# A change to a kernel

A Trainium2 kernel in Tile for eight cores. Each change is traced through the code before it is run; then its result is given, and at the end why.

## The inputs

From the reference program:

~~~python
D_MODEL = 1024
BATCH = 1
SEQ = 512
DEPTH = 1
D_MIX = D_MODEL
D_POOL = D_MIX // 2
D_CONV = D_MIX - D_POOL
POOL_WINDOWS = (2, 4, 8, 16)
N_POOL_GROUPS = len(POOL_WINDOWS)
POOL_GROUP_DIM = D_POOL // N_POOL_GROUPS
N_CONV_HEADS = 8
CONV_WIDTH = 3
D_IN_PROJ = D_POOL + 3 * D_CONV
N_EXPERTS = 32
TOP_K = 4
D_FF = D_MODEL
SWIGLU_LIMIT = 7.0
SWIGLU_ALPHA = 1.702
EXPERT_BLOCK = 128
PLE_DIM = 256
DEEPNORM_ALPHA = (2.0 * DEPTH) ** 0.25
DEEPNORM_BETA = (8.0 * DEPTH) ** -0.25
LN_EPS = 1e-5
kernel_name = "hybrid_pool_shortconv_moe_deepnorm"
_first_inputs = setup_float32
_narrow_inputs = setup_float32
~~~

The reference program's inputs, by name, type and shape, before any split over the cores:

~~~text
x: bfloat16 [1, 512, 1024]
p: bfloat16 [1, 1, 512, 256]
w_in: bfloat16 [1, 1024, 2048]
pool_mix: bfloat16 [1, 4, 128, 128]
pool_scale: bfloat16 [1, 512]
conv_w: bfloat16 [1, 3, 512]
w_out: bfloat16 [1, 1024, 1024]
ln1_g: bfloat16 [1, 1024]
ln1_b: bfloat16 [1, 1024]
router_w: bfloat16 [1, 1024, 32]
router_b: bfloat16 [1, 32]
w_gate_up: bfloat16 [1, 32, 1024, 2048]
b_gate_up: bfloat16 [1, 32, 2048]
w_down: bfloat16 [1, 32, 1024, 1024]
b_down: bfloat16 [1, 32, 1024]
ln2_g: bfloat16 [1, 1024]
ln2_b: bfloat16 [1, 1024]
ple_proj: bfloat16 [1, 256, 1024]
ple_gate_w: bfloat16 [1, 1024, 1024]
ple_gate_b: bfloat16 [1, 1024]
ln3_g: bfloat16 [1, 1024]
ln3_b: bfloat16 [1, 1024]
~~~

## The kernel

This version passes the check below.

~~~python
import numpy as np
import ml_dtypes
import concourse.bass as bass
import concourse.tile as tile
from concourse import mybir
BF = mybir.dt.bfloat16
F32 = mybir.dt.float32
ALU = mybir.AluOpType
ACTF = mybir.ActivationFunctionType
PSUM = bass.MemoryType.PSUM
SYNC = mybir.DependencyInfo(mybir.DependencyClass.Sync, mybir.DependencyReason.DATA)
AX = ("core_a", "core_b", "hbm")
ALPHA = 2.0 ** 0.25
S = 96
NE = 4
EPS = 1e-5
DEPTH = 5
NBX = 511 // S
def input_shard_spec():
    return {
        "w_gate_up": (None, AX, None, None),
        "b_gate_up": (None, AX, None),
        "w_down": (None, AX, None, None),
        "b_down": (None, AX, None),
    }
def _tables():
    bf = ml_dtypes.bfloat16
    ident = np.eye(128)
    t = np.arange(128)
    upper = (t[:, None] < t[None, :]).astype(np.float64)
    ones = np.ones((128, 128))
    sel = np.zeros((128, 4, 64))
    for p in range(128):
        for n in range(4):
            sel[p, n, n * 16 + p % 16] = 1.0
    avg = np.zeros((128, 128))
    for p in range(128):
        avg[p, p % 64] = 1.0 / 1024
        avg[p, p % 64 + 64] = 1.0 / 1024
    iota = np.broadcast_to(np.arange(S), (128, S))
    sel1 = np.zeros((128, 2, 64))
    for p in range(128):
        for n in range(2):
            sel1[p, n, (2 * (p // 16 % 2) + n) * 16 + p % 16] = 1.0
    base = np.concatenate([upper, ones, sel.reshape(128, 256), avg, iota, sel1.reshape(128, 128), ident], axis=1)
    pms = np.zeros((8, 128, 514))
    for r in range(8):
        w = (2, 4, 8, 16)[r // 2]
        first = r % 2 == 0
        pm = np.zeros((128, 4, 128))
        for tt in range(128):
            cnt = min(tt + 1, w)
            for k in range(w):
                if tt - k >= 0:
                    pm[tt - k, 0, tt] += 1.0 / (cnt if first else w)
                    pm[tt - k, 1, tt] += 1.0 / w
                else:
                    pm[tt - k + 128, 2, tt] += 1.0 / w
                    if not first:
                        pm[tt - k + 16, 3, tt] += 1.0 / w
            pm[tt, 0, tt] -= 1.0
            pm[tt, 1, tt] -= 1.0
        pms[r, :, 0:512] = pm.reshape(128, 512)
        pms[r, :, 512:514] = 0.0 if first else 1.0
    return base.astype(bf), pms.astype(bf)
def kernel(tc, ins, outs):
    nc = tc.nc
    out = outs[0]
    cb_np, pm_np = _tables()
    cb_d = nc.inline_tensor(cb_np, name="cst_bf")
    pm_d = nc.inline_tensor(pm_np, name="cst_pool")
    x = ins["x"][0]
    w_in = ins["w_in"][0]
    w_out = ins["w_out"][0]
    wgu = ins["w_gate_up"][0]
    wdn = ins["w_down"][0]
    G8 = [list(range(8))]
    from contextlib import ExitStack
    with ExitStack() as st:
        wp = st.enter_context(tc.tile_pool(name="wring", bufs=12))
        cp = st.enter_context(tc.tile_pool(name="const", bufs=1))
        pp = st.enter_context(tc.tile_pool(name="psum", bufs=2, space=PSUM))
        recv1 = cp.tile([128, 2, 1024], BF, name="recv1")
        x1 = cp.tile([128, 2, 4, 512], BF, name="x1")
        gall = cp.tile([128, 4, 32], F32, name="gall")
        recv2 = cp.tile([128, 4, 1024], BF, name="recv2")
        every = cp.tile([128, 4, 1024], BF, name="every")
        cc = st.enter_context(tc.collective(
            replica_groups=G8, shared_outs=[recv1[:], x1[:], gall[:], recv2[:], every[:]], sems=11))
        sem = cc.sems
        pid = nc.partition_id()
        g = pid // 2
        chain, gate = [], []
        def wdma(o, i):
            d = nc.sync.dma_start(out=o, in_=i)
            if len(chain) >= DEPTH:
                tc.add_manual_dep(d.ins, chain[-DEPTH].ins.name, SYNC, reason="throttle")
            chain.append(d)
            if gate:
                after(d, gate.pop(0))
            return d
        def after(i, *pre):
            for p_ in pre:
                tc.add_manual_dep(i.ins, p_.ins.name, SYNC, reason="order")
            return i
        stA = ExitStack()
        ap_ = stA.enter_context(tc.tile_pool(name="phaseA", bufs=1))
        tok = pid % 2
        xb = ap_.tile([128, 2, 1024], BF, name="xb")
        x_v = x.rearrange("(b n p) d -> b p n d", b=2, p=128)[bass.ds(tok, 1)].squeeze(0)
        NCB = 896 + S
        cb = cp.tile([128, NCB], BF, name="cb")
        xh = ap_.tile([16, 1024], BF, name="xh")
        rw = ap_.tile([128, 8, 32], BF, name="rw")
        nc.scalar.dma_start(out=cb[:], in_=cb_d[:, :])
        nc.scalar.dma_start(out=xh[:], in_=x[240:256, :])
        for n in range(2):
            nc.sync.dma_start(out=xb[:, n], in_=x_v[:, n])
        w_in_v = w_in.rearrange("(k p) (s c) -> p k s c", p=128, s=4)
        wi = {}
        for s_ in (0, 2, 3, 1):
            wi[s_] = ap_.tile([128, 8, 128], BF, name=f"wi{s_}")
            nc.sync.dma_start(out=wi[s_][:], in_=w_in_v[:, :, s_, bass.ds(g * 128, 128)])
        pm = ap_.tile([128, 514], BF, name="pm")
        nc.scalar.dma_start(out=pm[:], in_=pm_d[bass.ds(pid, 1), :, :].squeeze(0))
        ident = cb[:, 768 + S:896 + S]
        upper = cb[:, 0:128]
        ones = cb[:, 128:256]
        vec1 = ap_.tile([4, 128], BF, name="vec1")
        nc.gpsimd.dma_start(out=vec1[0:3, :], in_=ins["conv_w"][0][:, bass.ds(g * 128, 128)])
        nc.gpsimd.dma_start(out=vec1[3:4, :], in_=ins["pool_scale"][:, bass.ds(g * 128, 128)])
        pmix = ap_.tile([128, 128], BF, name="pmix")
        nc.gpsimd.dma_start(out=pmix[:], in_=ins["pool_mix"][0].rearrange("g c d -> (g c) d")[bass.ds(g * 128, 128), :])
        wo_p = ap_.tile([128, 1024], BF, name="wo_p")
        nc.sync.dma_start(out=wo_p[:], in_=w_out[bass.ds(g * 128, 128), :])
        wo_c = ap_.tile([128, 1024], BF, name="wo_c")
        nc.sync.dma_start(out=wo_c[:], in_=w_out[bass.ds(g * 128 + 512, 128), :])
        nc.sync.dma_start(out=rw[:], in_=ins["router_w"][0].rearrange("(k p) e -> p k e", p=128))
        vec = ap_.tile([112, 128], BF, name="vec")
        lnp = ("ln1_g", "ln1_b", "ln2_g", "ln2_b", "ln3_g", "ln3_b")
        for i, nm in enumerate(lnp[:2]):
            nc.gpsimd.dma_start(out=vec[64 + 8 * i:72 + 8 * i, :], in_=ins[nm][0].rearrange("(k c) -> k c", c=128))
        rb = ap_.tile([1, 32], BF, name="rb")
        nc.gpsimd.dma_start(out=rb[:], in_=ins["router_b"][:, :])
        xo = cp.tile([128, 512], BF, name="xo")
        xo_v = x.rearrange("(n r j) d -> r n j d", n=4, r=8)
        for hh in range(2):
            nc.gpsimd.dma_start(out=xo[64 * hh:64 * hh + 64, :], in_=xo_v[bass.ds(pid, 1), :, :, 512 * hh:512 * hh + 512].squeeze(0))
        nc.scalar.dma_start(out=vec[0:64, :], in_=ins["b_gate_up"][0].rearrange("e (f c) -> (e f) c", c=128))
        for i, nm in enumerate(lnp[2:], 2):
            nc.scalar.dma_start(out=vec[64 + 8 * i:72 + 8 * i, :], in_=ins[nm][0].rearrange("(k c) -> k c", c=128))
        gu_t, dn_t = {}, {}
        def load_gu(e, c):
            src = wgu[e].rearrange("(k p) (u f) -> p k u f", p=128, u=2)
            t = wp.tile([128, 8, 2, 256], BF, name="wch", tag="wch")
            gu_t[e, c] = t
            for u in range(2):
                for q in range(2):
                    yield wdma(t[:, 4 * q:4 * q + 4, u, :], src[:, 4 * q:4 * q + 4, u, 256 * c:256 * c + 256])
        def load_dn(e, d):
            src = wdn[e].rearrange("(f p) d -> p f d", p=128)
            t = wp.tile([128, 8, 512], BF, name="wch", tag="wch")
            dn_t[e, d] = t
            for q in range(4):
                yield wdma(t[:, 2 * q:2 * q + 2, :], src[:, 2 * q:2 * q + 2, 512 * d:512 * d + 512])
        def stream():
            for e in range(2):
                for c in range(4):
                    yield from load_gu(e, c)
                for d in range(2):
                    yield from load_dn(e, d)
        feed = stream()
        def pieces(cnt, *pre):
            gate[:] = pre * DEPTH
            for _ in range(cnt):
                next(feed, None)
        pieces(4)
        avgf = cp.tile([128, 128], F32, name="avgf")
        identf = cp.tile([128, 128], F32, name="identf")
        onesf = cp.tile([128, 64], F32, name="onesf")
        iota = cp.tile([128, S], F32, name="iota")
        mhalf = cp.tile([128, 1], F32, name="mhalf")
        nc.gpsimd.memset(onesf[:], 1.0)
        nc.gpsimd.memset(mhalf[:], -0.5)
        nc.gpsimd.tensor_copy(identf[:], ident)
        nc.gpsimd.tensor_copy(avgf[:], cb[:, 512:640])
        nc.gpsimd.tensor_scalar(iota[:], cb[:, 640:640 + S], -2000.0, None, ALU.add)
        dumz = ap_.tile([128, 512], BF, name="dumz")
        nc.vector.memset(dumz[:], 0.0)
        wps = pp.tile([128, 512], F32, name="y", tag="y")
        for _ in range(9):
            nc.tensor.matmul(wps[:], dumz[:, 0:128], dumz[:], start=True, stop=True)
        xT = ap_.tile([128, 8, 272], BF, name="xT")
        ps = pp.tile([128, 8, 16], BF, name="y", tag="y")
        for k in range(8):
            nc.tensor.transpose(ps[:, k, :], xh[:, 128 * k:128 * k + 128], ident[0:16, 0:16])
        nc.vector.tensor_copy(xT[:, :, 0:16], ps[:])
        for n in range(2):
            for q in range(2):
                ps = pp.tile([128, 4, 128], BF, name="tp", tag=("tp", "cmb")[q])
                for k in range(4):
                    kk = 4 * q + k
                    nc.tensor.transpose(ps[:, k, :], xb[:, n, 128 * kk:128 * kk + 128], ident)
                dst = xT[:, 4 * q:4 * q + 4, 16 + 128 * n:144 + 128 * n]
                if q == 0:
                    nc.vector.tensor_copy(dst, ps[:])
                else:
                    nc.scalar.copy(dst, ps[:])
        v_ps = pp.tile([128, 3, 128], F32, name="gu", tag="gu")
        for n, (o_, c_) in enumerate(((0, 16), (16, 128), (144, 128))):
            for k in range(8):
                vlast = nc.tensor.matmul(v_ps[0:c_, n, :], xT[:, k, o_:o_ + c_], wi[0][:, k, :], start=(k == 0), stop=(k == 7))
        ps = pp.tile([128, 4], BF, name="tp", tag="tp")
        after(nc.tensor.transpose(ps[:], vec1[:], ident[0:4, 0:4]), vlast)
        vc1 = ap_.tile([128, 4], F32, name="vc1")
        nc.vector.tensor_copy(vc1[:], ps[:])
        diag = ap_.tile([128, 3, 128], BF, name="diag")
        for q in range(3):
            nc.vector.tensor_scalar(diag[:, q, :], ident, vc1[:, q:q + 1], None, ALU.mult)
        v_sb = ap_.tile([128, 3, 128], BF, name="v_sb")
        nc.scalar.copy(v_sb[0:16, 0, :], v_ps[0:16, 0, :])
        nc.scalar.copy(v_sb[:, 1:3, :], v_ps[:, 1:3, :])
        def chan(dst, w, lo, cnt):
            for k in range(8):
                nc.tensor.matmul(dst[:, 0:cnt], w[:, k, :], xT[:, k, lo:lo + cnt], start=(k == 0), stop=(k == 7))
        c_ps = pp.tile([128, 258], F32, name="y", tag="y")
        chan(c_ps, wi[2], 14, 258)
        c_sb = ap_.tile([128, 258], F32, name="c_sb")
        nc.scalar.copy(c_sb[:], c_ps[:])
        nc.vector.tensor_tensor(c_sb[:, 0:2], c_sb[:, 0:2], pm[:, 512:514], ALU.mult)
        d_ps = pp.tile([128, 2, 128], F32, name="cmb", tag="cmb")
        nc.tensor.matmul(d_ps[:, 0, :], v_sb[:, 1, :], pm[:, 0:128], start=True, stop=False)
        nc.tensor.matmul(d_ps[:, 0, :], v_sb[0:16, 0, :], pm[0:16, 384:512], start=False, stop=True)
        nc.tensor.matmul(d_ps[:, 1, :], v_sb[:, 2, :], pm[:, 128:256], start=True, stop=False)
        nc.tensor.matmul(d_ps[:, 1, :], v_sb[:, 1, :], pm[:, 256:384], start=False, stop=True)
        vv_ps = pp.tile([128, 258], F32, name="y", tag="y")
        chan(vv_ps, wi[3], 14, 258)
        dT = ap_.tile([128, 256], BF, name="dT")
        nc.scalar.copy(dT[:], d_ps[:].rearrange("c n t -> c (n t)"))
        u_sb = ap_.tile([128, 258], BF, name="u_sb")
        nc.vector.tensor_mul(u_sb[:], vv_ps[:], c_sb[:])
        cv_ps = pp.tile([128, 256], F32, name="tp", tag="tp")
        for k in range(3):
            nc.tensor.matmul(cv_ps[:], diag[:, k, :], u_sb[:, k:256 + k], start=(k == 0), stop=(k == 2))
        cv_sb = ap_.tile([128, 256], F32, name="cv_sb")
        nc.vector.tensor_copy(cv_sb[:], cv_ps[:])
        yp_ps = pp.tile([128, 256], F32, name="cmb", tag="cmb")
        nc.tensor.matmul(yp_ps[:], pmix[:], dT[:], start=True, stop=True)
        yP = ap_.tile([128, 256], BF, name="yP")
        nc.scalar.activation(yP[:], yp_ps[:], ACTF.Copy, scale=vc1[:, 3:4])
        b_ps = pp.tile([128, 256], F32, name="cmb", tag="cmb")
        chan(b_ps, wi[1], 16, 256)
        yC = ap_.tile([128, 256], BF, name="yC")
        nc.vector.tensor_mul(yC[:], b_ps[:], cv_sb[:])
        snd1 = ap_.tile([128, 2, 2, 512], BF, name="snd1")
        wo_ps = {}
        for d in range(2):
            for n in range(2):
                wo_ps[d, n] = pp.tile([128, 512], F32, name="gu", tag=("gu", "y")[n])
                nc.tensor.matmul(wo_ps[d, n][:], yP[:, 128 * n:128 * n + 128], wo_p[:, 512 * d:512 * d + 512], start=True, stop=False)
        for d in range(2):
            sl = slice(512 * d, 512 * d + 512)
            for n in range(2):
                nc.tensor.matmul(wo_ps[d, n][:], yC[:, 128 * n:128 * n + 128], wo_c[:, sl], start=False, stop=True)
                if n == 0:
                    ev0 = nc.scalar.copy(snd1[:, d, n, :], wo_ps[d, n][:])
                else:
                    ev = nc.vector.tensor_copy(snd1[:, d, n, :], wo_ps[d, n][:])
            cc.remote_dma_broadcast_einops(recv1[:, :, sl], snd1[:, d], remote_sem=sem[d], rearrange="R (S j) n f -> S (R j) n f")
            cc.wait_inc(sem[d], 16, acquire=[recv1[:, :, sl]])
        pieces(11, ev)
        ps = pp.tile([128, 80], BF, name="tp", tag="tp")
        vt_i = nc.tensor.transpose(ps[:], vec[0:80, :], ident[0:80, 0:80])
        wps = pp.tile([128, 512], F32, name="cmb", tag="cmb")
        for _ in range(3):
            after(nc.tensor.matmul(wps[:], cb[:, 0:128], cb[:, 0:512], start=True, stop=True), vt_i)
        vcol = cp.tile([128, 80], F32, name="vcol")
        nc.vector.tensor_copy(vcol[:], ps[:])
        rwg = ap_.tile([128, 8, 32], F32, name="rwg")
        nc.vector.tensor_tensor(rwg[:], rw[:], vcol[:, 64:72].unsqueeze(2).to_broadcast([128, 8, 32]), ALU.mult)
        rwb = ap_.tile([128, 8, 32], F32, name="rwb")
        nc.vector.tensor_tensor(rwb[:], rw[:], vcol[:, 72:80].unsqueeze(2).to_broadcast([128, 8, 32]), ALU.mult)
        rbf = ap_.tile([1, 32], F32, name="rbf")
        nc.vector.tensor_copy(rbf[:], rb[:])
        cps = pp.tile([64, 2, 32], F32, name="tp", tag="tp")
        for k in range(8):
            nc.tensor.matmul(cps[:, 0, :], onesf[:, 0:64], rwg[:, k, :], start=(k == 0), stop=(k == 7))
        dum = ap_.tile([64, 1], F32, name="dum")
        nc.scalar.activation(dum[:], onesf[0:64, 0:1], ACTF.Exp)
        bc = {}
        def broadcast_rows(lo_, hi_, *pre):
            for i in range(lo_, hi_):
                row_tile(i, lnp[i], *pre)
        def row_tile(i, nm, *pre):
            t = cp.tile([128, 512], BF, name="bc_" + nm)
            top = 80 if i < 2 else 112
            ps = pp.tile([128, 4, 128], F32, name="bcp", tag=("gu", "cmb")[i % 2])
            for c in range(4):
                for hh in range(2):
                    k = 64 + 8 * i + 4 * hh + c
                    after(nc.tensor.matmul(ps[64 * hh:64 * hh + 64, c, :], ident[64:top, k:k + 1].to_broadcast([top - 64, 64]), vec[64:top, :], start=True, stop=True), *pre)
            if i == 1:
                nc.vector.tensor_copy(t[:], ps[:].rearrange("p c f -> p (c f)"))
            else:
                nc.scalar.copy(t[:], ps[:].rearrange("p c f -> p (c f)"))
            bc[nm] = t
        def gather_own(recv, nn, col, nq, between=None):
            zp = pp.tile([128, 512], F32, name="cmb", tag="cmb")
            w = 512 // nq
            for hh in range(2):
                if hh and between:
                    between()
                for q in range(nq):
                    for n in range(nn):
                        zp_i = nc.tensor.matmul(zp[64 * hh:64 * hh + 64, w * q:w * q + w], cb[:, col + 64 * n:col + 64 + 64 * n],
                                                recv[:, n, 512 * hh + w * q:512 * hh + w * q + w], start=(n == 0), stop=(n == nn - 1))
            return zp, zp_i
        def zbuf(pool, nm):
            z = pool.tile([128, 513], F32, name=nm, bufs=1)
            nc.gpsimd.memset(z[:, 512:513], float(np.sqrt(512 * EPS)))
            return z
        lo, hi, full = slice(0, 256), slice(256, 512), slice(0, 512)
        def ln_half(pool, z, s2, h, a, b):
            cols = (lo, hi)[h]
            i_ = nc.vector.scalar_tensor_tensor(z[:, cols], a[:, cols], ALPHA, b[:, cols], ALU.mult, ALU.add, accum_out=s2[:, h, 0:1])
            nc.gpsimd.tensor_scalar(s2[:, h, 2:3], s2[:, h, 0:1], -1.0, None, ALU.mult)
            sq = pool.tile([128, 257], BF, name="sq", tag="sq", bufs=2)
            nc.scalar.activation(sq[:, 0:256 + h], z[:, 256 * h:256 * h + 256 + h], ACTF.Square, accum_out=s2[:, h, 1:2])
            return i_
        def ln(pool, z, s2, gb, bb, outs_):
            mp = pp.tile([128, 3], F32, name="tp", tag="tp")
            for h in range(2):
                mp_i = nc.tensor.matmul(mp[:], avgf[:], s2[:, h, :], start=(h == 0), stop=(h == 1))
            var = pool.tile([128, 1], F32, name="var", tag="var")
            nc.vector.tensor_scalar(var[:], mp[:, 0:1], mp[:, 2:3], mp[:, 1:2], ALU.mult, ALU.add)
            rstd = pool.tile([128, 1], F32, name="rstd", tag="rstd")
            nc.gpsimd.tensor_tensor(rstd[:], var[:], mhalf[:], ALU.pow)
            zg = pool.tile([128, 512], F32, name="zg", tag="zg", bufs=1)
            nc.vector.scalar_tensor_tensor(zg[:], z[:, 0:512], mp[:, 0:1], gb[:], ALU.subtract, ALU.mult)
            for o, cols in outs_:
                nc.vector.scalar_tensor_tensor(o[:, cols], zg[:, cols], rstd[:], bb[:, cols], ALU.mult, ALU.add)
            return mp, rstd, zg, mp_i
        def warm(cnt, *pre):
            wps = pp.tile([128, 512], F32, name="y", tag="y")
            for _ in range(cnt):
                after(nc.tensor.matmul(wps[:], cb[:, 0:128], cb[:, 0:512], start=True, stop=True), *pre)
        z = zbuf(ap_, "z")
        broadcast_rows(0, 2)
        zp, zp_i = gather_own(recv1, 2, 640 + S, 1)
        s2 = cp.tile([128, 2, 3], F32, name="s2a")
        for h in range(2):
            z_i = ln_half(ap_, z, s2, h, xo, zp)
        for k in range(8):
            after(nc.tensor.matmul(cps[:, 1, :], onesf[:, 0:64], rwb[:, k, :], start=(k == 0), stop=False), zp_i)
        nc.tensor.matmul(cps[:, 1, :], onesf[0:1, 0:64], rbf[:], start=False, stop=True)
        c10 = ap_.tile([64, 2, 32], F32, name="c10")
        after(nc.vector.tensor_copy(c10[:], cps[:]), z_i)
        zT = []
        for q in range(2):
            ztp = pp.tile([128, 2, 128], F32, name="y", tag="y")
            for j in range(2):
                jj = 2 * q + j
                nc.tensor.transpose(ztp[:, j, :], z[:, 128 * jj:128 * jj + 128], identf[:])
            zTq = ap_.tile([128, 2, 128], F32, name=f"zT{q}")
            zT.append(zTq)
            nc.vector.tensor_copy(zTq[:], ztp[:])
        x1b = ap_.tile([128, 512], BF, name="x1b")
        x1f = cp.tile([128, 512], F32, name="x1f")
        ms, rstd, zg, _ = ln(ap_, z, s2, bc["ln1_g"], bc["ln1_b"], [])
        lp = pp.tile([64, 32], F32, name="gu", tag="gu")
        order = [0, 1, 4, 5, 2, 3, 6, 7]
        for k in order:
            lg_i = nc.tensor.matmul(lp[:], zT[k % 4 // 2][:, k % 2, 64 * (k // 4):64 * (k // 4) + 64], rwg[:, k, :], start=(k == 0), stop=(k == 7))
        warm(11, lg_i)
        t1 = ap_.tile([64, 32], F32, name="t1")
        nc.vector.scalar_tensor_tensor(t1[:], c10[:, 0, :], ms[0:64, 2:3], lp[:], ALU.mult, ALU.add)
        lg = ap_.tile([64, 32], F32, name="lg")
        nc.vector.scalar_tensor_tensor(lg[:], t1[:], rstd[0:64, :], c10[:, 1, :], ALU.mult, ALU.add)
        mx = ap_.tile([64, 8], F32, name="mx")
        nc.vector.max(mx[:], lg[:])
        nm = ap_.tile([64, 1], F32, name="nm")
        nm_i = nc.vector.tensor_scalar(nm[:], mx[:, 0:1], -1.0, None, ALU.mult)
        ex = ap_.tile([64, 32], F32, name="ex")
        nc.scalar.activation(ex[:], lg[:], ACTF.Exp, bias=nm[:])
        dum2 = ap_.tile([64, 1], F32, name="dum2")
        nc.scalar.activation(dum2[:], ex[:, 0:1], ACTF.Sigmoid)
        after(nc.vector.scalar_tensor_tensor(x1b[:], zg[:], rstd[:], bc["ln1_b"][:], ALU.mult, ALU.add), nm_i)
        ssum = ap_.tile([64, 1], F32, name="ssum")
        exm = ap_.tile([64, 32], F32, name="exm")
        nc.vector.scalar_tensor_tensor(exm[:], lg[:], mx[:, 3:4], ex[:], ALU.is_ge, ALU.mult, accum_out=ssum[:])
        rs = ap_.tile([64, 1], F32, name="rs")
        nc.vector.reciprocal(rs[:], ssum[:])
        gown = ap_.tile([64, 32], F32, name="gown")
        gown_i = nc.vector.tensor_scalar(gown[:], exm[:], rs[:], None, ALU.mult)
        cc.remote_dma_broadcast_einops(gall[:], gown[:], remote_sem=sem[3], repeat="R (n j) f -> S (R j) n f", sizes={"n": 4})
        for h, sm in enumerate((sem[2], sem[8])):
            cc.remote_dma_broadcast_einops(x1[:, h], x1b[64 * h:64 * h + 64, :], remote_sem=sm, repeat="R (n j) f -> S (R j) n f", sizes={"n": 4})
        cc.wait_inc(sem[3], 16, acquire=[gall[:]])
        for h, sm in enumerate((sem[2], sem[8])):
            cc.wait_inc(sm, 16, acquire=[x1[:, h]])
        broadcast_rows(2, 6, gown_i)
        warm(4, gown_i)
        pieces(100, gown_i)
        vpid = nc.vector.partition_id()
        gl = cp.tile([128, 4, NE], F32, name="gl")
        nc.vector.tensor_copy(gl[:], gall[:, :, bass.ds(vpid * NE, NE)])
        ml = cp.tile([128, 4, NE], BF, name="ml")
        nc.vector.tensor_scalar(ml[:], gl[:], 0.0, None, ALU.is_gt)
        po_ps = pp.tile([128, 4, NE], F32, name="y", tag="y")
        for n in range(4):
            for i in range(n):
                nc.tensor.matmul(po_ps[:, n, :], ones, ml[:, i, :], start=(i == 0), stop=False)
            nc.tensor.matmul(po_ps[:, n, :], upper, ml[:, n, :], start=(n == 0), stop=True)
        tot_ps = pp.tile([128, NE], F32, name="gu", tag="gu")
        for n in range(4):
            po_last = nc.tensor.matmul(tot_ps[:], ones, ml[:, n, :], start=(n == 0), stop=(n == 3))
        wps = pp.tile([128, 512], F32, name="cmb", tag="cmb")
        for _ in range(5):
            after(nc.tensor.matmul(wps[:], cb[:, 0:128], cb[:, 0:512], start=True, stop=True), po_last)
        pm_ = cp.tile([128, 4, NE], F32, name="pm_")
        nc.vector.scalar_tensor_tensor(pm_[:], ml[:], -2000.0, po_ps[:], ALU.mult, ALU.add)
        Sd = cp.tile([128, NE, 4, S], BF, name="Sd")
        Gt = cp.tile([128, NE, 512], BF, name="Gt")
        def mk_Sd(dst, pos, *pre):
            after(nc.vector.tensor_tensor(dst, iota[:].unsqueeze(1).to_broadcast([128, 4, S]),
                                          pos.to_broadcast([128, 4, S]), ALU.is_equal), *pre)
        def mk_Gt(src, g_, dst, *pre):
            Sg = sp.tile([128, 4, S + 1], BF, name="Sg", tag="Sg")
            after(nc.vector.tensor_tensor(Sg[:, :, 0:S], src, g_.to_broadcast([128, 4, S]), ALU.mult), *pre)
            nc.vector.tensor_copy(Sg[:, :, S:S + 1], g_)
            ps = pp.tile([128, 4, 128], BF, name="tp", tag="tp")
            for n in range(4):
                nc.tensor.transpose(ps[0:S + 1, n, :], Sg[:, n, :], ident)
            nc.scalar.copy(dst[0:S + 1].rearrange("p (n t) -> p n t", n=4), ps[0:S + 1])
        mk_Sd(Sd[:, 0], pm_[:, :, 0:1])
        over = cp.tile([1, 2], F32, name="over")
        flag = cp.tile([1, 1], mybir.dt.int32, name="flag")
        thr = cp.tile([1, NBX], F32, name="thr")
        nc.gpsimd.tensor_scalar(thr[:], iota[0:1, 1:1 + NBX], 2000.0, float(S), ALU.add, ALU.mult)
        nc.vector.tensor_reduce(over[:, 0:1], tot_ps[0:1, :], mybir.AxisListType.X, ALU.max)
        hits = cp.tile([1, NBX], F32, name="hits")
        nc.vector.tensor_scalar(hits[:], thr[:], over[:, 0:1], 0.0, ALU.is_lt, ALU.add, accum_out=over[:, 1:2])
        nc.vector.tensor_copy(flag[:], over[:, 1:2])
        after(nc.vector.scalar_tensor_tensor(x1f[:], zg[:], rstd[:], bc["ln1_b"][:], ALU.mult, ALU.add), gown_i)
        stA.close()
        sp = st.enter_context(tc.tile_pool(name="phaseB", bufs=2, reuse_waits="tile"))
        ysb = sp.tile([128, NE, 1024], BF, name="ysb", bufs=1)
        nc.gpsimd.dma_start(out=ysb[S:S + 1, :, :], in_=ins["b_down"][:, :, :])
        pgb = cp.tile([1, 1024], BF, name="pgb")
        after(nc.gpsimd.dma_start(out=pgb[:], in_=ins["ple_gate_b"][:, :]), gown_i)
        pown = cp.tile([64, 256], BF, name="pown")
        after(nc.gpsimd.dma_start(out=pown[:], in_=ins["p"][0, 0].rearrange("(n r j) d -> r n j d", n=4, r=8)[bass.ds(pid, 1)].squeeze(0)), gown_i)
        acc = sp.tile([128, 2, 4, 512], BF, name="acc", bufs=1)
        snd2 = sp.tile([128, 4, 4, 256], BF, name="snd2", bufs=1)
        nc.gpsimd.memset(acc[:], 0.0)
        def gather(src):
            xbT = sp.tile([128, 8, S], BF, name="xbT", tag="xbT")
            for q in range(2):
                ps = pp.tile([128, 4, S], F32, name="gu", tag="gu")
                for k in range(4):
                    for n in range(4):
                        nc.tensor.matmul(ps[:, k, :], x1[:, q, n, 128 * k:128 * k + 128], src[:, n, :], start=(n == 0), stop=(n == 3))
                if q == 0:
                    nc.scalar.copy(xbT[:, 0:4, :], ps[:])
                else:
                    ev = nc.vector.tensor_copy(xbT[:, 4:8, :], ps[:])
            return xbT, ev
        def swiglu(bias, c, wt, xbT, hT, *pre):
            bias = bias[:].rearrange("p (u f) -> p u f", u=2)
            ps = pp.tile([128, 2, 2, S], F32, name="gu", tag="gu")
            for u in range(2):
                for f in range(2):
                    for k in range(8):
                        nc.tensor.matmul(ps[:, u, f, :], wt[:, k, u, 128 * f:128 * f + 128], xbT[:, k, :], start=(k == 0), stop=(k == 7))
            tb = sp.tile([128, 2, 2, S], BF, name="tb", tag="tb")
            after(nc.vector.tensor_tensor(tb[:], ps[:], bias[:, :, 2 * c:2 * c + 2].unsqueeze(3).to_broadcast([128, 2, 2, S]), ALU.add), *pre)
            gt = sp.tile([128, 2, S], BF, name="gt", tag="gt")
            nc.vector.tensor_scalar(gt[:], tb[:, 0], 7.0, None, ALU.min)
            sg = sp.tile([128, 2, S], BF, name="sg", tag="sg")
            nc.scalar.activation(sg[:], gt[:], ACTF.Sigmoid, scale=1.702)
            ut = sp.tile([128, 2, S], BF, name="ut", tag="ut")
            nc.vector.tensor_scalar(ut[:], tb[:, 1], 7.0, -7.0, ALU.min, ALU.max)
            nc.vector.tensor_mul(gt[:], gt[:], sg[:])
            return nc.vector.scalar_tensor_tensor(hT[:, 2 * c:2 * c + 2, :], ut[:], 1.0, gt[:], ALU.add, ALU.mult)
        def down(hT, wt, dst):
            ps = pp.tile([128, 512], F32, name="y", tag="y")
            for f in range(8):
                nc.tensor.matmul(ps[0:S, :], hT[:, f, :], wt[:, f, :], start=(f == 0), stop=(f == 7))
            nc.scalar.copy(dst, ps[0:S, :])
        def overflow():
            rv = nc.values_load(flag[:], min_val=0, max_val=NBX, skip_runtime_bounds_check_because="a sum of NBX comparisons")
            with tc.If(rv != 0):
                pos2 = sp.tile([128, 4, NE], F32, name="pos2", bufs=1)
                nc.vector.tensor_copy(pos2[:], pm_[:])
                with tc.For_i(0, rv, 1):
                    nc.vector.tensor_scalar(pos2[:], pos2[:], float(-S), None, ALU.add)
                    stg = snd2[:].rearrange("p d n f -> p (d n f)")
                    with tc.For_i(0, NE, 1) as e:
                        one = bass.ds(e, 1)
                        pe = sp.tile([128, 4, 1], F32, name="pe", bufs=1)
                        nc.vector.tensor_copy(pe[:], pos2[:, :, one])
                        ge = sp.tile([128, 4, 1], F32, name="ge", bufs=1)
                        nc.vector.tensor_copy(ge[:], gl[:, :, one])
                        be = sp.tile([128, 16], F32, name="be", bufs=1)
                        nc.vector.tensor_copy(be[:], vcol[:, bass.ds(16 * e, 16)])
                        Sd2 = sp.tile([128, 4, S], BF, name="Sd2", bufs=1)
                        Gt2 = sp.tile([128, 512], BF, name="Gt2", bufs=1)
                        y2 = sp.tile([128, 1024], BF, name="y2", bufs=1)
                        mk_Sd(Sd2[:], pe[:])
                        mk_Gt(Sd2[:], ge[:], Gt2)
                        xbT, _ = gather(Sd2)
                        hT = sp.tile([128, 8, S], BF, name="hT", tag="hT")
                        src = wgu[one].squeeze(0).rearrange("(k p) (u f) -> p k u f", p=128, u=2)
                        gus = stg.rearrange("p (k u f) -> p k u f", k=8, u=2)
                        for c in range(4):
                            for u in range(2):
                                nc.gpsimd.dma_start(out=gus[:, :, u, :], in_=src[:, :, u, 256 * c:256 * c + 256])
                            swiglu(be, c, gus, xbT, hT)
                        dns = stg.rearrange("p (f d) -> p f d", f=8)
                        for d in range(2):
                            nc.gpsimd.dma_start(out=dns, in_=wdn[one].squeeze(0).rearrange("(f p) d -> p f d", p=128)[:, :, 512 * d:512 * d + 512])
                            down(hT, dns, y2[0:S, 512 * d:512 * d + 512])
                            for n in range(4):
                                ps = pp.tile([128, 512], F32, name="cmb", tag="cmb")
                                nc.tensor.matmul(ps[:], Gt2[0:S, 128 * n:128 * n + 128], y2[0:S, 512 * d:512 * d + 512], start=True, stop=True)
                                nc.vector.tensor_add(acc[:, d, n, :], ps[:], acc[:, d, n, :])
        def combine(es, d, n, *pre):
            sl = slice(512 * d, 512 * d + 512)
            ps = pp.tile([128, 512], F32, name="cmb", tag="cmb")
            for i, ee in enumerate(es):
                nc.tensor.matmul(ps[:], Gt[0:S + 1, ee, 128 * n:128 * n + 128], ysb[0:S + 1, ee, sl], start=(i == 0), stop=(i == len(es) - 1))
            after(nc.vector.tensor_add(acc[:, d, n, :], ps[:], acc[:, d, n, :]), *pre)
        fin = {}
        def finish(d):
            e, wt = NE - 1, dn_t[NE - 1, d]
            tiles = {}
            for n in (0, 2):
                tiles[n] = pp.tile([128, 512], F32, name="cmb", tag="cmb")
            ps = pp.tile([128, 512], F32, name="y", tag="y")
            for f in range(8):
                fin[d, f] = nc.tensor.matmul(ps[0:S, :], hT[:, f, :], wt[:, f, :], start=(f == 0), stop=(f == 7))
                if d == 1 and f in (0, 2):
                    after(fin[d, f], fin[0, 7] if f == 0 else fin[0])
            for n in (1, 3):
                tiles[n] = pp.tile([128, 512], F32, name="gu", tag="gu")
            for q in range(2):
                lq = slice(256 * q, 256 * q + 256)
                dq = slice(512 * d + 256 * q, 512 * d + 256 * q + 256)
                if q == 0:
                    nc.scalar.copy(ysb[0:S, e, dq], ps[0:S, lq])
                else:
                    nc.vector.tensor_copy(ysb[0:S, e, dq], ps[0:S, lq])
            for q in range(2):
                lq = slice(256 * q, 256 * q + 256)
                dq = slice(512 * d + 256 * q, 512 * d + 256 * q + 256)
                for n in (0, 1, 2, 3):
                    if n % 2 == 0:
                        after(nc.tensor.matmul(tiles[n][:, lq], ident, acc[:, d, n, lq], start=True, stop=False), fin[d, 7])
                    fin[d] = nc.tensor.matmul(tiles[n][:, lq], Gt[0:S + 1, e, 128 * n:128 * n + 128], ysb[0:S + 1, e, dq], start=(n % 2 == 1), stop=True)
                for n in (0, 1, 2, 3):
                    if n % 2 == 0:
                        nc.scalar.copy(snd2[:, 2 * d + q, n, :], tiles[n][:, lq])
                    else:
                        i_ = nc.vector.tensor_add(snd2[:, 2 * d + q, n, :], tiles[n][:, lq], acc[:, d, n, lq])
                sm = sem[(4, 5, 9, 10)[2 * d + q]]
                cc.remote_dma_broadcast_einops(recv2[:, :, dq], snd2[:, 2 * d + q], remote_sem=sm, rearrange="R (S j) n f -> S (R j) n f")
                cc.wait_inc(sm, 16, acquire=[recv2[:, :, dq]])
            return i_
        cmb_i, h_i = [], []
        xbT, ev = gather(Sd[:, 0])
        for e in range(NE):
            hT = sp.tile([128, 8, S], BF, name="hT", tag="hT")
            if e < NE - 1:
                mk_Sd(Sd[:, e + 1], pm_[:, :, e + 1:e + 2], ev)
            mk_Gt(Sd[:, e], gl[:, :, e:e + 1], Gt[:, e], ev)
            for c in range(4):
                if e >= 2:
                    for i in range(2 * c, 2 * c + 2):
                        combine(((0, 1), (2,))[e - 2], i // 4, i % 4)
                h_i = [swiglu(vcol[:, 16 * e:16 * e + 16], c, gu_t[e, c], xbT, hT, *h_i)]
            if e < NE - 1:
                xbT, ev = gather(Sd[:, e + 1])
            for d in range(2):
                if e < NE - 1:
                    down(hT, dn_t[e, d], ysb[0:S, e, 512 * d:512 * d + 512])
                else:
                    cmb_i.append(finish(d))
            if e == 0:
                h_i = []
                overflow()
                for e in range(2, NE):
                    for c in range(4):
                        list(load_gu(e, c))
                    for d in range(2):
                        list(load_dn(e, d))
                plep = wp.tile([128, 2, 1024], BF, name="wch", tag="wch")
                wdma(plep[:], ins["ple_proj"][0].rearrange("(k p) d -> p k d", p=128))
        pg_t = []
        pg_v = ins["ple_gate_w"][0].rearrange("(k p) d -> p k d", p=128)
        for q in range(2):
            t = wp.tile([128, 4, 1024], BF, name="wch", tag="wch")
            pg_t.append(t)
            for kk in range(4):
                after(wdma(t[:, kk, :], pg_v[:, 4 * q + kk, :]), cmb_i[0 if q + kk == 0 else 1])
        ps = pp.tile([128, 2, 64], BF, name="tp", tag="tp")
        for k in range(2):
            after(nc.tensor.transpose(ps[:, k, :], pown[:, 128 * k:128 * k + 128], ident[0:64, 0:64]), fin[1])
        pT = cp.tile([128, 2, 64], BF, name="pT")
        nc.vector.tensor_copy(pT[:], ps[:])
        ps = pp.tile([128, 512], F32, name="gu", tag="gu")
        for k in range(2):
            for hh in range(2):
                nc.tensor.matmul(ps[64 * hh:64 * hh + 64, :], pT[:, k, :], plep[:, k, 512 * hh:512 * hh + 512], start=(k == 0), stop=(k == 1))
        ple = sp.tile([128, 512], BF, name="ple", bufs=1)
        nc.vector.tensor_copy(ple[:], ps[:])
        gps = pp.tile([128, 512], F32, name="gu", tag="gu")
        for hh in range(2):
            nc.tensor.matmul(gps[64 * hh:64 * hh + 64, :], ones[0:1, 0:64], pgb[0:1, 512 * hh:512 * hh + 512], start=True, stop=False)
        z2 = zbuf(sp, "z2")
        zp, zp_i = gather_own(recv2, 4, 256, 2, lambda: warm(6))
        warm(4, zp_i)
        s2b = sp.tile([128, 2, 3], F32, name="s2b", bufs=1)
        for h in range(2):
            ln_half(sp, z2, s2b, h, x1f, zp)
        x2b = sp.tile([128, 512], BF, name="x2b", bufs=1)
        x2f = sp.tile([128, 512], F32, name="x2f", bufs=1)
        *_, mp_i = ln(sp, z2, s2b, bc["ln2_g"], bc["ln2_b"], [(x2b, lo), (x2b, hi), (x2f, full)])
        wps = pp.tile([128, 512], F32, name="y", tag="y")
        for _ in range(6):
            after(nc.tensor.matmul(wps[:], cb[:, 0:128], cb[:, 0:512], start=True, stop=True), mp_i)
        x2T = sp.tile([128, 4, 128], BF, name="x2T", bufs=1)
        for q in range(2):
            ps = pp.tile([128, 2, 128], BF, name="tp", tag="tp")
            for j in range(2):
                jj = 2 * q + j
                nc.tensor.transpose(ps[:, j, :], x2b[:, 128 * jj:128 * jj + 128], ident)
            nc.scalar.copy(x2T[:, 2 * q:2 * q + 2, :], ps[:])
        order = [0, 1, 4, 5, 2, 3, 6, 7]
        for k in order:
            for hh in range(2):
                nc.tensor.matmul(gps[64 * hh:64 * hh + 64, :], x2T[:, k % 4, 64 * (k // 4):64 * (k // 4) + 64], pg_t[k // 4][:, k % 4, 512 * hh:512 * hh + 512], start=False, stop=(k == 7))
        sgm = sp.tile([128, 512], F32, name="sgm", bufs=1)
        w3 = zbuf(sp, "w3")
        s2c = sp.tile([128, 2, 3], F32, name="s2c", bufs=1)
        for h, cols in enumerate((lo, hi)):
            nc.scalar.activation(sgm[:, cols], gps[:, cols], ACTF.Sigmoid)
            nc.vector.tensor_mul(sgm[:, cols], sgm[:, cols], ple[:, cols])
            ln_half(sp, w3, s2c, h, x2f, sgm)
        o = sp.tile([128, 512], BF, name="o", bufs=1)
        ln(sp, w3, s2c, bc["ln3_g"], bc["ln3_b"], [(o, full)])
        o_v = out[0].rearrange("(n p) d -> p n d", p=128)
        for hh in range(2):
            sl = slice(512 * hh, 512 * hh + 512)
            cc.remote_dma_broadcast_einops(every[:, :, sl], o[64 * hh:64 * hh + 64, :], remote_sem=sem[6 + hh], repeat="R (n j) f -> S (R j) n f", sizes={"n": 4})
            cc.wait_inc(sem[6 + hh], 16, acquire=[every[:, :, sl]])
            (nc.sync, nc.scalar)[hh].dma_start(out=o_v[:, :, sl], in_=every[:, :, sl])
~~~

## The check

Each version is built for the chip and then run in the instruction-level simulator with its race detector on. The run must end, and the outputs must be finite and agree with the reference within bounds. A version can fail by a data race, a semaphore race, a deadlock, NaN or inf, wrong values, a read of memory that it has not written, or a refusal by the build. The simulator fills memory that was never written with NaN and refuses most reads of bytes that still belong to an earlier tile. Tile gives a tile its slot at its first write; tiles of one tag take their slots in the order in which the code first writes them, while other ready work may be reordered; a deadlock over slots is found when the kernel is built.

## Change 1, to the kernel above

~~~diff
--- before.py
+++ after.py
@@ -3,6 +3,8 @@
 import concourse.bass as bass
 import concourse.tile as tile
 from concourse import mybir
+from concourse.libnrt import ArmIdentity
+from concourse.kernels.custom_comms.operand import get_peer_info
 BF = mybir.dt.bfloat16
 F32 = mybir.dt.float32
 ALU = mybir.AluOpType
@@ -84,7 +86,7 @@
         x1 = cp.tile([128, 2, 4, 512], BF, name="x1")
         gall = cp.tile([128, 4, 32], F32, name="gall")
         recv2 = cp.tile([128, 4, 1024], BF, name="recv2")
-        every = cp.tile([128, 4, 1024], BF, name="every")
+        every = cp.tile([128, 8, 512], BF, name="every")
         cc = st.enter_context(tc.collective(
             replica_groups=G8, shared_outs=[recv1[:], x1[:], gall[:], recv2[:], every[:]], sems=11))
         sem = cc.sems
@@ -649,8 +651,18 @@
         o = sp.tile([128, 512], BF, name="o", bufs=1)
         ln(sp, w3, s2c, bc["ln3_g"], bc["ln3_b"], [(o, full)])
         o_v = out[0].rearrange("(n p) d -> p n d", p=128)
+        arms = [ArmIdentity(k, n=512) for k in range(512)]
+        at = {(a.node_id_4 % 2, a.logical): a.pa for a in arms}
+        for arm in tc.SwitchCoreId([mybir.EngineType.Pool], n=256):
+            rank = arm.logical % 8
+            root = at[arm.node_id_4 % 2, arm.logical - rank]
+            mask = get_peer_info(arm.pa, root).peer_dma_mask
+            cc.remote_dma(every[:, rank, :], o[:], remote_sem=sem[6], pid=root.pnc, routing_id=root.rid, dma_engine_mask=mask)
+            if rank == 0:
+                got = sum(get_peer_info(at[arm.node_id_4 % 2, arm.logical + r], root).peer_dma_mask.bit_count() for r in range(8))
+                cc.wait_inc(sem[6], got, acquire=[every[:]])
+        o_v = out[0].rearrange("(n r j) d -> n j r d", n=4, r=8)
         for hh in range(2):
-            sl = slice(512 * hh, 512 * hh + 512)
-            cc.remote_dma_broadcast_einops(every[:, :, sl], o[64 * hh:64 * hh + 64, :], remote_sem=sem[6 + hh], repeat="R (n j) f -> S (R j) n f", sizes={"n": 4})
-            cc.wait_inc(sem[6 + hh], 16, acquire=[every[:, :, sl]])
-            (nc.sync, nc.scalar)[hh].dma_start(out=o_v[:, :, sl], in_=every[:, :, sl])
+            for n in range(4):
+                p0 = 64 * hh + 16 * n
+                (nc.sync, nc.scalar)[hh].dma_start(out=o_v[n, :, :, 512 * hh:512 * hh + 512], in_=every[p0:p0 + 16, :, :])
~~~

### Trace

1. The diff, hunk by hunk.
 - Hunk 1 imports `ArmIdentity` and `get_peer_info`. It touches no memory.
 - Hunk 2 changes `every` from `[128, 4, 1024]` to `[128, 8, 512]` BF. It stays in pool `const` and in `shared_outs`, and `sems=11` is unchanged.
 - Hunk 3 adds `arms`, `at` and a `tc.SwitchCoreId` over the Pool engine. Each arm sends `o[:]` to `every[:, rank, :]` on `root`, on `sem[6]`.
 - Within it, only the arm with `rank == 0` issues `cc.wait_inc(sem[6], got, acquire=[every[:]])`.
 - The two broadcasts on `sem[6]` and `sem[7]`, and their two waits, are removed.
 - `o_v` gets a new view, and two output DMAs become eight, outside the switch.

2. Size of `every`. Before, 4 * 1024 * 2 = 8192 bytes per partition; after, 8 * 512 * 2 = 8192. Space does not move, and no other line of the kernel reads or writes `every`. This closes.

3. Layout of the output view, tried with numbers.
 - Core r loads `xo` from `x.rearrange("(n r j) d -> r n j d", n=4, r=8)`, so partition 64*hh + 16*n + j holds token 128*n + 16*r + j, columns 512*hh to 512*hh + 511. `o` keeps that arrangement.
 - The arm stores all 128 partitions in `every[:, r, :]`, shape `[128, 512]` against `o[:]` of `[128, 512]`.
 - First trip, hh=0, n=0: p0=0, `every[0:16, :, :]` is [16, 8, 512], and `o_v[0, :, :, 0:512]` is [j=16, r=8, 512].
 - Middle trip, hh=0, n=3: p0=48, partitions 48..63, tokens 384..511.
 - Last trip, hh=1, n=3: p0=112, partitions 112..127, columns 512..1023.
 - All 512 tokens and 1024 columns are covered once. On a core whose `every` is complete the values land correctly.

4. Legality of the output DMA. The SBUF side takes its partitions from dim 0, `p0:p0+16`, and later dims stay in the row: 8 * 512 elements, which is the whole row. The DRAM side steps rows. SP and ACT issue these without a cast. The Trainium skill's DMA page ties only transpose, accumulate and cast to one kind of issuer, and none is used here. The pieces write disjoint parts of `out`, so the two queues need no order between them. This closes.

5. Which core receives what? `rank = arm.logical % 8`, and `root` is `at[..., arm.logical - rank]`, that is, the identity with rank 0 in the same group of eight.
 - Rank 0: root is itself, destination `every[:, 0, :]` on itself.
 - Rank 3: destination `every[:, 3, :]` on rank 0.
 - Rank 7: destination `every[:, 7, :]` on rank 0.
 All eight slices, one per rank, land on rank 0. None is addressed to ranks 1 to 7.

6. Semaphore count at the root. Each sender uses `dma_engine_mask=mask` from `get_peer_info(arm.pa, root)`, and `got` sums `bit_count()` of the same kind of mask for r = 0..7. If each engine in a mask adds one, the sum equals the increments. The Trainium skill says that each participating engine posts a +1 after its data. The body of `remote_dma` is not printed, so its exact increment cannot be checked. `sem[6]` has no other use in this version and `sem[7]` has none, so a different increment meeting the wait is not visible. The wait asks for the full sum rather than a partial count, so at the root it covers all eight slices.

7. Could the root wait forever? The senders reach their arm after `ln(sp, w3, ...)` writes `o`, and nothing in that path depends on rank 0's final wait. Ranks 1 to 7 do not wait after sending. No cycle appears in the printed lines. Whether `SwitchCoreId` with `n=256` and keys from 512 identities selects exactly the right arm depends on library lines that are left out.

8. Order of the output reads at the root. `acquire=[every[:]]` names the whole tile, and the eight DMAs read slices of it later in code order. Tile tracks that access and supplies the waits to the SP and ACT queues. The root closes.

9. The output reads on the other cores. The question is who writes `every` on rank 3 before
 `(nc.sync, nc.scalar)[hh].dma_start(out=o_v[n, :, :, 512 * hh:512 * hh + 512], in_=every[p0:p0 + 16, :, :])`.
 - That statement sits outside the switch and has no rank condition, so all eight cores run it.
 - The only writes into `every` in the code are the remote DMAs of step 5, all aimed at rank 0.
 - No memset or copy fills `every` elsewhere.
 - The old code used `remote_dma_broadcast_einops`, which filled every core's copy and was followed by an acquiring wait on every core. Both went with the removed block.
 Rank 3 therefore reads 128 * 8192 bytes that nothing has written. The simulator fills such bytes with NaN, so its `out` receives NaN in every element. The same holds for ranks 1, 2, 4, 5, 6 and 7.

10. Could those outputs be one shared array, overwritten by the root? In the passing code every core stores the whole of `out` with nothing ordering the cores, and the race detector is on. That fits a separate output per core. If it were shared, the unwritten copies would compete with the root's values. Whether the check compares only one core's output is not printed. If it does, and a DMA of NaN bytes is tolerated, the version survives.

11. Remaining places. `o` is read by the remote send in Pool's arm and has no later writer, so its lifetime is not disturbed. The `arm.pa` and `root.pnc` lookups are host-side values. Nothing else moved.

12. Weighing. The root's path is consistent in layout, count and order. Seven of eight cores copy a never-written `every` to their output on every schedule. This ranks first, because it needs no timing. It is a read of unwritten memory, and with the NaN fill it is most likely to surface as NaN in the outputs rather than as a refused read of another tile's bytes. A refusal over the new interfaces is possible but not shown by any printed line. The forecast is a failure by NaN, with the root-only comparison of step 10 as the main route to a pass.

Verdict before the run: it produces NaN or inf (chance of passing: 32 in 100).

### Result

The version read memory that it had not written, or went out of bounds.

~~~text
concourse.bass_interp.WorkerFailure: Worker process crashed during simulation: 2 (exit code 1), 3 (exit code 1), 4 (exit code 1), 6 (exit code 1), 8 (exit code 1)
Worker 2 raised RuntimeError: Attempt to read data for sbuf tensor every_107 (id: 10) accessed memory that's uninitialized
(The other workers' errors are in this exception's `raised`, and on stderr.)
~~~

## Why change 1 failed

Another version passed the same check. Against the failing version:

~~~diff
--- before.py
+++ after.py
@@ -87,6 +87,9 @@
         gall = cp.tile([128, 4, 32], F32, name="gall")
         recv2 = cp.tile([128, 4, 1024], BF, name="recv2")
         every = cp.tile([128, 8, 512], BF, name="every")
+        dumz = cp.tile([128, 512], BF, name="dumz")
+        nc.vector.memset(dumz[:], 0.0)
+        nc.vector.memset(every[:], 0.0)
         cc = st.enter_context(tc.collective(
             replica_groups=G8, shared_outs=[recv1[:], x1[:], gall[:], recv2[:], every[:]], sems=11))
         sem = cc.sems
@@ -187,8 +190,6 @@
         nc.gpsimd.tensor_copy(identf[:], ident)
         nc.gpsimd.tensor_copy(avgf[:], cb[:, 512:640])
         nc.gpsimd.tensor_scalar(iota[:], cb[:, 640:640 + S], -2000.0, None, ALU.add)
-        dumz = ap_.tile([128, 512], BF, name="dumz")
-        nc.vector.memset(dumz[:], 0.0)
         wps = pp.tile([128, 512], F32, name="y", tag="y")
         for _ in range(9):
             nc.tensor.matmul(wps[:], dumz[:, 0:128], dumz[:], start=True, stop=True)
~~~

The change sends every slice to one core. Each arm runs `cc.remote_dma(every[:, rank, :], o[:], remote_sem=sem[6], pid=root.pnc, ...)`, and `root` is the identity whose `logical` is `arm.logical - rank`, so all eight slices land in the root's `every`. The output loop stands after the switch and has no rank condition, so the other seven cores also run `dma_start(..., in_=every[p0:p0 + 16, :, :])` on a buffer that nothing wrote there.

The wait does not help them. `cc.wait_inc` only declares a count, and only the `rank == 0` arm declares it; the join pads the other arms up to it. Their reads therefore go ahead with no data, and worker 2's is refused: "sbuf tensor every_107 ... uninitialized".

The deciding rule is the check's: SBUF memory never written may as a rule not be read by a `dma_start`. In the earlier kernel the `repeat=` broadcast pushed `every` to all eight cores.

In the repair, `nc.vector.memset(every[:], 0.0)` removes the message but only silences it: seven cores now store zeros. Without that refusal the failing version would store in those seven outputs whatever their SBUF held. Whether that harms depends on whether anything but the root's output is used, which the printed code does not settle; a chip was not run.

The trace in hindsight. Step 9 decided it: unwritten `every` on seven cores, read outside the switch. The cause was right, but the manner was not. Step 9's "its `out` receives NaN in every element" and step 12's "most likely to surface as NaN in the outputs" are false: the simulator refused the read as uninitialized, so no NaN reached an output. Step 7's "Ranks 1 to 7 do not wait after sending" is false: after the join their reads of `every` wait for the padded count, which the join itself supplies. Step 10's tolerated NaN route is closed by the message. Its question of which outputs are compared is answered only so far: likely not those seven, since the version with zeros passed. Steps 6 and 7 leaned on left-out library lines.

To carry over. When a broadcast to all cores is replaced by sends to one root, check whether the statements after the core switch still read the destination on the other cores, and what wrote it there.
